# Two-layer token backbone with mixers, attention and sixteen routed experts

A Trainium2 kernel in Tile, and a series of changes to it. Each change is traced through the code, then its result is given.

The kernel takes 512 tokens through a first layer with mixers and sixteen experts, then the last 256 through attention and a second set of sixteen experts. Weights stream from DRAM in the order of `plan`: `feed` hands one over, and `pump` keeps loads running through a rotation of slots from the raw pools, the split pool and finally `xres[:, 0:2]`. In the last phase the experts run in eight pairs, with 64 token slots per expert, through aux banks, and the weighted results add up in the four acc banks of `total`, which the closing loop multiplies by the `g2` rows and adds to `xres`. A `tc.If` branch serves tokens beyond the 64 slots of an expert. Reads and writes of a tile are ordered as the code traces them, and a tile's slot is freed after its last access.

## The inputs

The reference program's inputs, by name, type and shape:

~~~text
x: float32 [1, 256, 1024]
c: float32 [1, 1024]
ctx: float32 [1, 256, 1024]
c_ctx: float32 [1024]
norm1: float32 [2, 1024]
norm2: float32 [2, 1024]
w_ada: float32 [2, 1024, 6144]
b_ada: float32 [2, 6144]
ev_w_in: float32 [1, 1024, 2592]
ev_conv_w: float32 [1, 4, 512]
ev_conv_b: float32 [1, 512]
ev_lru_wa: float32 [1, 2, 8, 64, 64]
ev_lru_ba: float32 [1, 2, 512]
ev_lru_wi: float32 [1, 2, 8, 64, 64]
ev_lru_bi: float32 [1, 2, 512]
ev_lru_lam: float32 [1, 2, 512]
ev_gla_wg: float32 [1, 2, 16, 256]
ev_gla_bg: float32 [1, 2, 256]
ev_gla_norm: float32 [1, 128]
ev_w_out: float32 [1, 1024, 1024]
od_w_qkv: float32 [1, 1024, 1536]
od_q_norm: float32 [1, 128]
od_k_norm: float32 [1, 128]
od_w_o: float32 [1, 1024, 1024]
moe_wg: float32 [2, 1024, 4]
moe_bg: float32 [2, 4]
moe_we: float32 [2, 1024, 16]
moe_be: float32 [2, 16]
moe_w1: float32 [2, 16, 1024, 512]
moe_w3: float32 [2, 16, 1024, 512]
moe_w2: float32 [2, 16, 512, 1024]
~~~

## The kernel

This version passes the check below. Parts that the changes do not touch are left out, as marked.

~~~python
from contextlib import ExitStack
import numpy as np
import concourse.bass as bass
import concourse.tile as tile
from concourse import mybir
from concourse._compat import with_exitstack
from concourse.masks import make_identity
F32 = mybir.dt.float32
F32R = mybir.dt.float32r
BF16 = mybir.dt.bfloat16
I32 = mybir.dt.int32
AF = mybir.ActivationFunctionType
ALU = mybir.AluOpType
AX = mybir.AxisListType
PSUM = bass.MemoryType.PSUM
DRAM = bass.MemoryType.DRAM
P = 128
D = 1024
KD = D // P
NTOK = 512
EPS = 1e-6
NE = 16
FAR = 16384.0
HEADS = 4
CH = 64
GELU_C = 0.7978845608028654
ADA_PER = 2
ADA_GAP = 8
N_TMP0 = 6
N_WIDE = 8
N_TMP1 = 16
N_RAW2 = 3
N_RAW4 = 2
X4 = 1
YB = 1
B1_ = 1
ATT_LAG = 2
N_ACC = 4
N_RAW = 4
N_SPLIT = 4
@with_exitstack
def backbone(ctx, tc, I, out, dbg=None):
    nc = tc.nc
    act, dve, pool, pe, sp = nc.scalar, nc.vector, nc.gpsimd, nc.tensor, nc.sync
    const = ctx.enter_context(tc.tile_pool(name="const", bufs=1))
    rt = ctx.enter_context(tc.tile_pool(name="rt", bufs=1))
    raw_p = ctx.enter_context(tc.tile_pool(name="raw", bufs=N_RAW))
    split_p = ctx.enter_context(tc.tile_pool(name="split", bufs=N_SPLIT))
    acc_p = ctx.enter_context(tc.tile_pool(name="acc", bufs=N_ACC, space=PSUM))
    aux_p = ctx.enter_context(tc.tile_pool(name="aux", bufs=3, space=PSUM))
    ada_p = ctx.enter_context(tc.tile_pool(name="ada", bufs=1, space=PSUM))
    dram = ctx.enter_context(tc.tile_pool(name="dram", bufs=1, space=DRAM))
    def D_(name, ap):
        if dbg is not None:
            dbg(name, ap)
    def acc():
        return acc_p.tile([P, 512], F32, tag="acc", name="acc")
    def aux():
        return aux_p.tile([P, 512], F32, tag="aux", name="aux")
    order, where = [], {}
    slots = [(raw_p, "raw")] * N_RAW
    def plan(key, src):
        where[key] = len(order)
        order.append((key, src))
    def plan_unit(name, w, b):
        for h in range(2):
            plan((name, b, h), w[b, :, h * 2048:(h + 1) * 2048])
    def ada_src(l, j, k):
        return I["w_ada"][l].rearrange("(p k) n -> p k n", k=KD)[:, k, j * 2048:(j + 1) * 2048]
    loaded = {}
    state = {"next": 0, "turn": 0, "high": True}
    class Pair:
        def __init__(self, *tiles):
            self.tiles = tiles
        def __getitem__(self, key):
            a, b = key[1].start, key[1].stop
            return self.tiles[a // 1024][:, a % 1024:(b - 1) % 1024 + 1]
    def pump(end):
        while state["next"] < min(len(order), end):
            k, src = order[state["next"]]
            state["turn"] %= len(slots)
            pl, tag = slots[state["turn"]]
            if not tag:
                r = pl
                sp.dma_start(r, src)
            elif pl is split_p:
                r = Pair(*(pl.tile([P, 1024], F32R, tag=t, name="raw").bitcast(F32) for t in ("hi", "lo")))
                for n in range(2):
                    sp.dma_start(r.tiles[n], src[:, n * 1024:(n + 1) * 1024])
            else:
                r = pl.tile([P, 2048], F32, tag=tag, name="raw")
                sp.dma_start(r, src)
            loaded[k] = r
            state["next"] += 1
            state["turn"] += 1
    def feed(key):
        state["fed"] = where[key]
        pump(state["fed"] + len(slots))
        return loaded.pop(key)
    def more_slots(pl, n):
        slots[state["turn"]:state["turn"]] = [(pl, "raw")] * n
        pump(state["fed"] + 1 + len(slots))
    ada_left = [(l, j, k) for l in range(2) for j in range(3) for k in range(KD)]
    for _ in range(KD):
        plan(("ada", *ada_left[0]), ada_src(*ada_left.pop(0)))
    a_plan = []
    for n, b in enumerate((0, 1, 2, 3, 4)):
        for h in range(2):
            plan(("w_in", b, h), I["w_in"][b, :, h * 2048:(h + 1) * 2048])
            for _ in range(0 if n == 0 else ADA_PER):
                plan(("ada", *ada_left[0]), ada_src(*ada_left.pop(0)))
    for b in range(2):
        for h in (1, 0):
            plan(("w_out", b, h), I["w_out"][b, :, h * 2048:(h + 1) * 2048])
    def plan_ada(n):
        for a in ada_left[:n]:
            plan(("ada", *a), ada_src(*a))
        del ada_left[:n]
    plan_ada(ADA_GAP)
    def w13(n, l, e, h):
        w = I[("w1", "w3")[n]][l, e].rearrange("(p k) n -> p (k n)", k=KD)
        plan((n, l, e, h), w[:, h * 2048:(h + 1) * 2048])
    def w2_(l, e, h):
        w = I["w2"][l, e].rearrange("(p k) n -> p (k n)", k=4)
        plan((2, l, e, h), w[:, h * 2048:(h + 1) * 2048])
# ... lines 126 to 148 left out
    ident = const.tile([P, P], F32, name="ident")
    make_identity(nc, ident)
    cv = const.tile([P, KD, 2], F32, name="cv")
    sp.dma_start(cv, I["cvec"])
    n1c = const.tile([P, 2, KD], F32, name="n1c")
    sp.dma_start(n1c, I["n1c"])
    mod = [const.tile([P, 512], F32, name=f"mod{l}") for l in range(2)]
    for l in range(2):
        sp.dma_start(mod[l], I["bada"][l])
    cT = const.tile([P, KD, 42], F32, name="cT")
    pool.memset(cT, 0.0)
    ce = const.tile([P, KD, 2], F32, name="ce")
    act.activation(ce, cv, AF.Exp, scale=-1.0)
# ... lines 162 to 164 left out
    half_neg = const.tile([P, 16], F32, name="half_neg")
    pool.memset(half_neg, -0.5)
    def rsqrt(dst, ssum, n, scale):
        v = const.tile([P, n], F32, tag="rs_v", name="rs_v", bufs=3)
        dve.tensor_scalar(v, ssum, scale, EPS, op0=ALU.mult, op1=ALU.add)
        rsqrt_of(dst, v, n)
    def rsqrt_of(dst, v, n):
        t = const.tile([P, n], F32, tag="rs_t", name="rs_t", bufs=3)
        pool.tensor_tensor(dst, v, half_neg[:, 0:n], op=ALU.pow)
        dve.tensor_tensor(t, dst, dst, op=ALU.mult)
        dve.scalar_tensor_tensor(t, t, -0.5, v, op0=ALU.mult, op1=ALU.mult)
        dve.scalar_tensor_tensor(dst, t, 1.5, dst, op0=ALU.add, op1=ALU.mult)
    ada_ps = {}
    def ada_step(l, j, k):
        if k == 0:
            ada_ps["ps"] = ada_p.tile([P, 512], F32, tag="ada", name="ada")
        ps, b = ada_ps["ps"], 3 * l + j
        r = feed(("ada", l, j, k))
        for c in range(4):
            pe.matmul(ps[32 * c:32 * c + 32, :], cT[:, k, 10 - 2 * b:42 - 2 * b], r[:, c * 512:(c + 1) * 512],
                      start=(k == 0), stop=(k == KD - 1))
        if k == KD - 1:
            dve.tensor_tensor(mod[l], ps, mod[l], op=ALU.add)
    ada_todo = [(l, j, k) for l in range(2) for j in range(3) for k in range(KD)]
    def ada_go(n):
        for _ in range(min(n, len(ada_todo))):
            ada_step(*ada_todo.pop(0))
    def ada_cols(l):
        ps = aux()
        for q in range(4):
            pe.transpose(ps[:, q * P:(q + 1) * P], mod[l][:, q * P:(q + 1) * P], ident)
        v = ps.rearrange("p (q c r) -> p q c r", q=4, c=4)
        r0 = 6 * l
        A1 = const.tile([P, KD, 2], F32, name=f"A1{l}")
        B1 = const.tile([P, KD, 2], F32, name=f"B1{l}")
# ... lines 200 to 205 left out
    def rows(alloc, i, b, m, c, row_alloc=None):
        t = alloc("modc")
        pool.dma_start(t.rearrange("(c r) n -> c r n", r=32)[c:c + 2, 0, :],
                       m.rearrange("(c r) n -> c r n", r=32)[c:c + 2, 2 * b + i, :])
        out_ = []
        for h in range(2):
            r = (row_alloc or alloc)("row")
            pool.partition_broadcast(r, t[32 * (c + h):32 * (c + h) + 1, :])
            out_.append(r)
        return out_
    def rows_pe(alloc, i, b, m, c):
        out_ = []
        for h in range(2):
            ps, r = aux(), alloc("row")
            n = 32 * (c + h) + 2 * b + i
            pe.matmul(ps, ident[:, n:n + 1].to_broadcast([P, P]), m, start=True, stop=True)
            act.activation(r, ps, AF.Copy)
            out_.append(r)
        return out_
    def carve(wide):
        left = []
        def take(name):
            if not left:
                w = wide(name)
                left.extend(w[:, m, :] for m in range(4))
            return left.pop(0)
        return take
    def scale2(alloc, l):
        n2 = alloc("n2")
        sp.dma_start(n2, I["n2rows"][l])
        dve.scalar_tensor_tensor(n2, mod[l], 1.0, n2, op0=ALU.add, op1=ALU.mult)
        return n2
    def split(src, on_act=True):
        hi = split_p.tile([P, 1024], F32R, tag="hi", name="whi")
        lo = split_p.tile([P, 1024], F32R, tag="lo", name="wlo")
        with ExitStack() as high:
            if state["high"]:
                high.enter_context(tc.high_priority())
            if on_act:
# ... lines 245 to 249 left out
    def mm3(ps, a, b, first, last):
        pe.matmul(ps, a[0], b[0], start=first, stop=False)
        pe.matmul(ps, a[0], b[1], start=False, stop=False)
        pe.matmul(ps, a[1], b[0], start=False, stop=last)
    pending = []
    def flush():
        todo = list(pending)
        pending.clear()
        for f in todo:
            f()
    def unit_cols(name, b, hT, done, tokens_still, tiles=range(4), halves=(0, 1), after=None, on_act=True,
                  by_tile=False):
        hh, hl = hT
        pss = {m: acc() for m in tiles}
        if by_tile:
            parts = []
# ... lines 266 to 296 left out
    xres = const.tile([P, 4, D], F32, name="xres")
    def norm_T(hp, wide):
        ss = const.tile([P, 4], F32, name="ss1")
        rs = const.tile([P, 4], F32, name="rs1")
        hhi = hp.tile([P, KD, NTOK], F32R, tag="hhi", name="hhi")
        hlo = hp.tile([P, KD, NTOK], F32R, tag="hlo", name="hlo")
        for t in range(4):
            jk = split_p.tile([P, D], F32R, tag="hi", name="jk")
# ... lines 305 to 327 left out
    rwt = rt.tile([P, 2, KD, 20], F32, name="rwt")
    rbt = rt.tile([P, 2, 20], F32, name="rbt")
    pri = rt.tile([P, 4], F32, name="pri")
    tri = rt.tile([P, 2, P], BF16, name="tri")
    iota = rt.tile([P, P], F32, name="iota")
    tid = rt.tile([P, 4], F32, name="tid")
    def load_router():
        sp.dma_start(rwt, I["rw"])
        sp.dma_start(rbt, I["rb"])
        sp.dma_start(pri, I["pri"])
        sp.dma_start(iota, I["iota"])
        sp.dma_start(tid, I["tid"])
        pool.memset(tri, 1.0)
        pool.affine_select(tri[:, 0, :], tri[:, 0, :], pattern=[[1, P]], compare_op=ALU.is_gt, fill=0.0,
                           base=0, channel_multiplier=-1)
    h2d = {l: dram.tile([(4, 2)[l] * P, D], F32, name=f"h2d{l}") for l in range(2)}
    yd = {l: dram.tile([2 * (4, 2)[l] * P, D], F32, name=f"yd{l}") for l in range(2)}
    def fetch_moe(l, d4, t, NT):
        ys = d4("ya"), d4("yb")
        for k, y in enumerate(ys):
            sp.dma_start(y, yd[l][(k * NT + t) * P:(k * NT + t + 1) * P, :])
        return ys
    def add_moe(l, ys, t, NT, g2):
        ya, yb = ys
        pool.tensor_tensor(ya, ya, yb, op=ALU.add)
        for n in range(2):
            sl = slice(n * 512, (n + 1) * 512)
            x = xres[:, 4 - NT + t, sl]
            dve.tensor_tensor(ya[:, sl], ya[:, sl], g2[n], op=ALU.mult)
            dve.tensor_tensor(x, x, ya[:, sl], op=ALU.add)
    class Route:
        pass
    ssq = rt.tile([P, 4, 2], F32, name="ssq")
    def square(t, n, jk):
        act.activation(jk, xres[:, t, n * 512:(n + 1) * 512], AF.Square, accum_out=ssq[:, t, n:n + 1])
        if n == 0:
            dve.tensor_scalar(ssq[:, t, 0:1], ssq[:, t, 0:1], 1.0 / D, EPS, op0=ALU.mult, op1=ALU.add)
        else:
            dve.scalar_tensor_tensor(ssq[:, t, 1:2], ssq[:, t, 1:2], 1.0 / D, ssq[:, t, 0:1],
                                     op0=ALU.mult, op1=ALU.add)
    def mod2(l, wide, tmp, streams):
        n2 = scale2(tmp, l)
        A2, B2 = {}, {}
        cut = carve(wide) if wide else tmp
        for i in streams:
            A2[i] = rows(tmp, i, 3 * l + 2, n2, 0, cut)
        for i in streams:
            B2[i] = rows(tmp, i, 3 * l + 1, mod[l], 2, cut)
        return A2, B2
    def route(l, NT, tmp, stream, h2_of, AB):
        R = Route()
        t0 = 4 - NT
        A2, B2 = AB
        pl = ada_p.tile([P, 512], F32, tag="ada", name="pl") if l else acc()
        R.h2 = {}
        def tile_(t):
            i = stream(t)
            x = xres[:, t0 + t, :]
            rs = rt.tile([P, 1], F32, tag=f"r2{t}", name="r2")
# ... lines 387 to 408 left out
        R.tile, R.logits = tile_, logits
        R.finish = lambda: route_end(R, l, NT, pl)
        return R
    def route_end(R, l, NT, pl):
        NTK = NT * P
        def st(name, *shape):
            return rt.tile([P, NT, *shape], F32, tag=name, name=name)
# ... lines 416 to 419 left out
        def bc(a, n=4):
            return a.to_broadcast([P, NT, n])
        def first_max(x, nm):
            m, eq, km, oh = st(nm + "m", 1), st(nm + "e", 4), st(nm + "k", 1), st(nm + "o", 4)
            dve.tensor_reduce(m, x, axis=AX.X, op=ALU.max)
            dve.tensor_tensor(eq, x, bc(m), op=ALU.is_equal)
            dve.tensor_tensor(eq, eq, pri3, op=ALU.mult)
            dve.tensor_reduce(km, eq, axis=AX.X, op=ALU.max)
            dve.tensor_tensor(oh, pri3, bc(km), op=ALU.is_equal)
            return m, oh
# ... lines 430 to 441 left out
        M = [st(f"M{k}", 4, 4) for k in range(2)]
# ... lines 443 to 446 left out
        M = [m.rearrange("p t g e -> p t (g e)") for m in M]
        Mb = rt.tile([P, NT, NE], BF16, tag="Mb", name="Mb")
# ... lines 449 to 465 left out
        cnt = rt.tile([P, 1], F32, tag="cnt", name="cnt")
        R.cnt = rt.tile([P, 1], I32, tag="cnti", name="cnti")
        dve.tensor_reduce(cnt, pp[:, 64:64 + NE], axis=AX.X, op=ALU.max)
        dve.tensor_copy(R.cnt, cnt)
        def prepare():
# ... lines 471 to 473 left out
            for k in range(2):
                dve.tensor_tensor(tp_, M[k], pos, op=ALU.mult)
                dve.tensor_reduce(R.pk[k], tp_, axis=AX.X, op=ALU.add)
                v = rt.tile([P, NT, 3, NE], F32, tag=f"vals{k}", name=f"vals{k}")
                row = rt.tile([P, NT], F32, tag=f"dst{k}", name=f"dst{k}")
                dve.tensor_scalar(row, tid[:, 0:NT], float(k * NTK), None, op0=ALU.add)
                for n, s in enumerate((tid[:, 0:NT], row, wq[k].rearrange("p t o -> p (t o)"))):
                    dve.tensor_tensor(v[:, :, n, :], M[k], s.unsqueeze(2).to_broadcast([P, NT, NE]), op=ALU.mult)
                R.vals.append(v)
        def tables(base, nm):
            ps = aux()
            for n in range(2 * NT):
                t, k = n // 2, n % 2
                oh = rt.tile([P, P], F32, tag="oh", name="oh", bufs=2)
                dve.tensor_scalar(oh, iota, float(base), R.pk[k][:, t, :], op0=ALU.add, op1=ALU.is_equal)
                pe.matmul(ps[:, 0:48], oh, R.vals[k][:, t].rearrange("p a e -> p (a e)"),
                          start=(n == 0), stop=(n == 2 * NT - 1))
            w = rt.tile([P, NE], F32, tag=nm + "w", name=nm + "w")
            ix = rt.tile([P, 2 * NE], I32, tag=nm + "i", name=nm + "i")
            far = rt.tile([P, 2 * NE], F32, tag=nm + "f", name=nm + "f")
            dve.tensor_scalar(far, ps[:, 0:32], 0.0, FAR, op0=ALU.is_equal, op1=ALU.mult)
            dve.scalar_tensor_tensor(far, ps[:, 0:32], -1.0, far, op0=ALU.add, op1=ALU.add)
            dve.tensor_copy(ix, far)
            dve.tensor_copy(w, ps[:, 32:48])
            return ix, w
        R.M, R.pos, R.wq, R.prepare, R.tables = M, pos, wq, prepare, tables
        return R
    def gather(l, dst, idx):
        n = h2d[l].shape[0]
        pool.indirect_dma_start(out=dst, out_offset=None, in_=h2d[l],
                                in_offset=bass.IndirectOffsetOnAxis(ap=idx, axis=0),
                                bounds_check=n - 1, oob_is_err=False)
    def scatter(l, idx, src):
        n = yd[l].shape[0]
        pool.indirect_dma_start(out=yd[l], out_offset=bass.IndirectOffsetOnAxis(ap=idx, axis=0),
                                in_=src, in_offset=None, bounds_check=n - 1, oob_is_err=False)
    def spare(l, wk, d4, e, jx, jw, nb=2):
        ci = wk.tile([P, 2], I32, tag="ci", name="ci")
        cw = wk.tile([P, 1], F32, tag="cw", name="cw")
        dve.tensor_copy(ci[:, 0:1], jx[:, bass.ds(e, 1)])
        dve.tensor_copy(ci[:, 1:2], jx[:, bass.ds(e + NE, 1)])
        dve.tensor_copy(cw, jw[:, bass.ds(e, 1)])
        xg = d4("xgv")
        pool.memset(xg, 0.0)
        gather(l, xg, ci[:, 0:1])
        xT = d4("xTv")
        for hf in range(2):
            ps = aux()
            for kk in range(4):
                k = 4 * hf + kk
                pe.transpose(ps[:, kk * P:(kk + 1) * P], xg[:, k * P:(k + 1) * P], ident)
            act.activation(xT[:, hf * 512:(hf + 1) * 512], ps, AF.Copy)
        he = wk.tile([P, 4, P], F32, tag="he", name="hev", bufs=nb)
        for m in range(4):
            ps = aux()
            for n, w in enumerate((I["w1"], I["w3"])):
                wt = d4("wv")
                src = w[l, bass.ds(e, 1)].rearrange("o (p k) n -> (o p) k n", k=KD)
                sp.dma_start(wt.rearrange("p (k n) -> p k n", k=KD), src[:, :, m * P:(m + 1) * P])
                for k in range(KD):
                    pe.matmul(ps[:, n * P:(n + 1) * P], xT[:, k * P:(k + 1) * P], wt[:, k * P:(k + 1) * P],
                              start=(k == 0), stop=(k == KD - 1))
            sl = wk.tile([P, 512], F32, tag="sl", name="slv", bufs=nb)
            act.activation(sl[:, 0:P], ps[:, 0:P], AF.Silu)
            dve.tensor_tensor(he[:, m, :], sl[:, 0:P], ps[:, P:2 * P], op=ALU.mult)
        ps = aux()
        for k in range(4):
            pe.transpose(ps[:, k * P:(k + 1) * P], he[:, k, :], ident)
        hT = wk.tile([P, 512], F32, tag="sl", name="hTv", bufs=nb)
        act.activation(hT, ps, AF.Copy)
        y = d4("yv")
        for m in range(4):
            wt = d4("wv")
            src = I["w2"][l, bass.ds(e, 1)].rearrange("o (k p) n -> (o p) k n", p=P)
            sp.dma_start(wt.rearrange("p (k n) -> p k n", k=4), src[:, :, m * 256:(m + 1) * 256])
            ps = aux()
            for k in range(4):
                pe.matmul(ps[:, 0:256], hT[:, k * P:(k + 1) * P], wt[:, k * 256:(k + 1) * 256],
                          start=(k == 0), stop=(k == 3))
            act.activation(y[:, m * 256:(m + 1) * 256], ps[:, 0:256], AF.Copy, scale=cw)
        scatter(l, ci[:, 1:2], y)
# ... lines 555 to 558 left out
    hp = pa.enter_context(tc.tile_pool(name="hp", bufs=1))
    tp = pa.enter_context(tc.tile_pool(name="tp", bufs=N_TMP0))
    wp = pa.enter_context(tc.tile_pool(name="wp", bufs=N_WIDE))
    def tmp(name="t"):
        return tp.tile([P, 512], F32, tag="t", name=name)
    def wide(name="w"):
        return wp.tile([P, 4, 512], F32, tag="w", name=name)
    hT = norm_T(hp, wide)
    pcol = const.tile([P, 4, 12], F32, name="pcol")
# ... lines 568 to 570 left out
    hb = const.tile([P, 4, 4], F32, name="hb")
    dve.tensor_scalar(hb, pcol[:, :, 5:9], 0.5, None, op0=ALU.mult)
    lam = pcol[:, :, 9:11]
    sp4, nsp4, e_, w_, w2s, s_ = (const.tile([P, 4, 2], F32, name=f"lam{n}") for n in range(6))
# ... lines 575 to 590 left out
    def take_xa(m, ps):
        act.activation(xa[:, m, :], ps, AF.Copy)
        v, o = (x[:, m, :].rearrange("p (s n) -> p s n", s=2) for x in (xa, u))
        dve.tensor_scalar(o, v, pcol[:, m, 2:3], pcol[:, m, 4:5], op0=ALU.mult, op1=ALU.add)
        for j in (0, 1, 3):
            a, b = max(0, 2 - j), 256 - max(0, j - 2)
            dve.scalar_tensor_tensor(o[:, :, a:b], v[:, :, a + j - 2:b + j - 2], pcol[:, m, j:j + 1], o[:, :, a:b],
                                     op0=ALU.mult, op1=ALU.add)
# ... lines 599 to 628 left out
    gbc = const.tile([P, 2, 2], F32, name="gbc")
    sp.dma_start(gbc, I["gbc"])
    gnb = const.tile([P, P], F32, name="gnb")
    sp.dma_start(gnb, I["gnb"])
    msk = const.tile([P, 2, P], I32, name="msk")
    sp.dma_start(msk, I["gmask"])
    wlr = hp.tile([P, KD, 32], F32, name="wlr")
# ... lines 636 to 645 left out
    def take_qk(m, ps):
        with tc.high_priority():
            act.activation(qk[:, m, :], ps, AF.Copy)
# ... lines 649 to 680 left out
    dec = const.tile([P, 4, 8], F32, name="dec")
# ... lines 682 to 695 left out
    def take_v(m, ps):
        with tc.high_priority():
            act.activation(vt[:, m, :], ps, AF.Copy)
# ... lines 699 to 705 left out
    S = {}
    for d in range(2):
        seq = list(range(8)) if d == 0 else [3, 2, 1, 0, 7, 6, 5, 4]
        for ct in range(2):
            n4 = 2 * d + ct
            dsb = [aux(), aux()]
            for c in seq[:-1]:
                pr, t = c % 2, c // 2
                row = slice(pr * CH, (pr + 1) * CH)
                for hp_ in range(2):
                    h = 2 * ct + hp_
                    pe.matmul(dsb[pr][hp_ * CH:(hp_ + 1) * CH, t * P:(t + 1) * P],
                              kdT[row, n4, t * P + hp_ * CH:t * P + (hp_ + 1) * CH],
                              vt[row, t, h * P:(h + 1) * P], start=True, stop=True)
            st = xres[:, n4, :].rearrange("p (c e) -> p c e", c=8)
            for n, c in enumerate(seq[:-1]):
# ... lines 722 to 730 left out
    def take_r(m, ps):
        th = sg[:, m, :]
        act.activation(th, ps, AF.Tanh, scale=0.5)
        dve.scalar_tensor_tensor(th, th, 1.0, ps, op0=ALU.add, op1=ALU.mult)
        th3 = th.rearrange("p (h e) -> p h e", h=4)
        dve.scalar_tensor_tensor(th3, th3, 0.5, gnb.unsqueeze(1).to_broadcast([P, 4, P]),
                                 op0=ALU.mult, op1=ALU.mult)
    unit_cols("w_in", 3, hT, take_r, True, after=lambda: ada_go(ADA_PER))
    oss = const.tile([P, 16], F32, name="oss")
    ors = const.tile([P, 16], F32, name="ors")
    ob = wide("ob")
    half = [slice(pr * CH, (pr + 1) * CH) for pr in range(2)]
    for tpr in range(2):
        at = {}
        for d in range(2):
            ps = [aux(), aux()]
            for ti in range(2):
                tok = slice((2 * tpr + ti) * P, (2 * tpr + ti + 1) * P)
                for ct in range(2):
                    for pr, row in enumerate(half):
                        pe.matmul(ps[pr][:, (2 * ti + ct) * P:(2 * ti + ct + 1) * P],
                                  kg[row, 2 * d + ct, tok], qg[row, 2 * d + ct, tok], start=True, stop=True)
            for pr in range(2):
                a = at[d, pr] = tmp("at")
                pool.memset(a, 0.0)
                dve.copy_predicated(a.rearrange("p (n i) -> p n i", n=4),
                                    msk[:, d:d + 1, :].to_broadcast([P, 4, P]),
                                    ps[pr].rearrange("p (n i) -> p n i", n=4))
        ps = [aux(), aux()]
        for ti in range(2):
            t = 2 * tpr + ti
            for ct in range(2):
# ... lines 763 to 768 left out
                for cp in range(2):
                    c = 2 * t + cp
                    dirs = [d for d in range(2) if c != (0, 3)[d]]
                    for d in dirs:
                        for pr, row in enumerate(half):
                            pe.matmul(ps[pr][half[cp], reg], qg[row, 2 * d + ct, c * CH:(c + 1) * CH],
                                      S[d, ct][row, c, :], start=False, stop=(d == dirs[-1]))
        for pr in range(2):
            o, jk = ob[:, 2 * tpr + pr, :], tmp("jk")
# ... lines 778 to 784 left out
    mhi = hp.tile([P, KD, NTOK], F32R, tag="hhi", name="mhi")
    mlo = hp.tile([P, KD, NTOK], F32R, tag="hlo", name="mlo")
# ... lines 787 to 796 left out
    def take_ga(m, ps):
        x2, x3 = tmp("ga2"), tmp("ga3")
        act.activation(x2, ps, AF.Square)
        dve.tensor_scalar(x2, x2, 0.044715, 1.0, op0=ALU.mult, op1=ALU.add)
        dve.tensor_tensor(x3, x2, ps, op=ALU.mult)
        act.activation(x3, x3, AF.Tanh, scale=GELU_C)
        dve.scalar_tensor_tensor(x3, x3, 1.0, ps, op0=ALU.add, op1=ALU.mult)
        dve.scalar_tensor_tensor(ya[:, m, :], x3, 0.5, ya[:, m, :], op0=ALU.mult, op1=ALU.mult)
    unit_cols("w_in", 4, hT, take_ga, False, after=lambda: ada_go(ADA_PER))
    for b in range(4):
        ps = aux()
# ... lines 808 to 815 left out
    for t in range(4):
        src = I["ctx"] if t < 2 else I["x"]
        pool.dma_start(xres[:, t, :], src[(t % 2) * P:(t % 2 + 1) * P, :])
    cut = carve(wide)
    g1 = [rows(tmp, i, 1, mod[0], 0, cut) for i in range(2)]
    AB = mod2(0, wide, tmp, (0, 1))
    h2x = {}
    def h2_of(t):
        if t % 2 == 0:
            h2x[t // 2] = wide("h2x").rearrange("p m n -> p (m n)").rearrange("p (t d) -> p t d", t=2)
        return h2x[t // 2][:, t % 2, :]
    for n in range(2):
        if n == 1:
            R = route(0, 4, tmp, lambda t: int(t < 2), h2_of, AB)
        def add_res(t, ps, n=n):
            y = tmp("y")
            sl = slice(n * 512, (n + 1) * 512)
            dve.tensor_tensor(y, ps, g1[int(t < 2)][n], op=ALU.mult)
            dve.tensor_tensor(xres[:, t, sl], xres[:, t, sl], y, op=ALU.add)
            square(t, n, y)
            if n == 1:
                R.tile(t)
                pending.append(lambda: R.logits(t))
        unit_cols("w_out", n, (mhi, mlo), add_res, True, halves=(1, 0), by_tile=(n == 1))
    ada_go(ADA_GAP)
# ... lines 841 to 845 left out
    raw2_p = ctx.enter_context(tc.tile_pool(name="raw2", bufs=N_RAW2, side="right", reuse_waits="tile"))
    more_slots(raw2_p, N_RAW2)
    pm = ExitStack()
    wk = pm.enter_context(tc.tile_pool(name="wk", bufs=2, reuse_waits="tile"))
    def d4(name):
        return wk.tile([P, D], F32, tag="d4", name=name, bufs=9)
    R.prepare()
    ix, wgt = R.tables(0, "t0")
    def rowt(name):
        return wk.tile([P, 512], F32, tag="g2", name=name, bufs=4)
    xs, hs = {}, {}
    y_junk = [wk.tile([P, 512], F32, name=f"jk{n}", bufs=1) for n in range(2)]
    def prep_x(e):
        xg = d4("xg")
        if e < 5:
            pool.memset(xg, 0.0)
        gather(0, xg, ix[:, e:e + 1])
        xh = wk.tile([P, KD, P], F32R, tag="xh", name="xh")
        xl = wk.tile([P, KD, P], F32R, tag="xl", name="xl")
# ... lines 865 to 873 left out
    def hidden(e, n, h):
        if h == 0:
            hs[e, n] = acc()
        raw = feed((n, 0, e, h))
        xh, xl = xs[e]
        for q in range(2):
            wh, wl = split(raw[:, q * 1024:(q + 1) * 1024])
            for kk in range(2):
                k = 4 * h + 2 * q + kk
                mm3(hs[e, n], (xh[:, k, :], xl[:, k, :]), [x[:, kk * 512:(kk + 1) * 512] for x in (wh, wl)],
                    k == 0, k == KD - 1)
    state["high"] = False
    back = wk.tile([P, 512], F32, name="back", bufs=1)
    def last_tokens():
        v = [rt.tile([P, 4, 1], F32, tag=f"lt{n}", name="lt") for n in range(4)]
# ... lines 889 to 897 left out
        for t in range(4):
            ow = rt.tile([P, P], F32, tag="oh", name="ow", bufs=2)
# ... lines 900 to 911 left out
    for e in range(NE):
        hidden(e, 0, 1)
        state["high"] = True
        sl = wk.tile([P, 512], F32, tag="sl", name="sl")
        act.activation(sl, hs[e, 0], AF.Silu)
# ... lines 917 to 920 left out
        he = wk.tile([P, 4, P], F32, tag="he", name="he")
        dve.tensor_tensor(he.rearrange("q k p -> q p k"), sl.rearrange("q (p k) -> q p k", k=4),
                          hs[e, 1].rearrange("q (p k) -> q p k", k=4), op=ALU.mult)
        ps = aux()
        for k in range(4):
            pe.transpose(ps[:, k * P:(k + 1) * P], he[:, k, :], ident)
        hh = wk.tile([P, 512], F32R, tag="hh", name="hh")
        hl = wk.tile([P, 512], F32R, tag="hl", name="hl")
        act.activation(hh, ps, AF.Copy)
        dve.tensor_tensor(hl, ps, hh.bitcast(F32), op=ALU.subtract)
        if e + 1 < NE:
            hidden(e + 1, 0, 0)
        py = [acc(), acc()]
        for h in range(2):
            raw = feed((2, 0, e, h))
# ... lines 936 to 947 left out
        if e == 4:
            g2 = [rows_pe(rowt, i, 2, mod[0], 2) for i in range(2)]
        if e < NE - 1:
            y = d4("y")
# ... lines 952 to 954 left out
    for t in range(4):
        add_moe(0, parts[t], t, 4, g2[int(t < 2)])
    for i, tiles in ((1, (0, 1)), (0, (2, 3))):
        y = d4("yl")
        for n in range(2):
            dve.tensor_tensor(y[:, n * 512:(n + 1) * 512], py[n], g2[i][n], op=ALU.mult)
        for t in tiles:
            for n in range(2):
                sl = slice(n * 512, (n + 1) * 512)
                ps = (acc, aux)[n]()
                pe.matmul(ps, back[:, t * P:(t + 1) * P], y[:, sl], start=True, stop=True)
                dve.tensor_tensor(xres[:, t, sl], xres[:, t, sl], ps, op=ALU.add)
# ... lines 967 to 972 left out
    hp1 = pb.enter_context(tc.tile_pool(name="hp1", bufs=1, reuse_waits="tile"))
    px = ExitStack()
    xp = px.enter_context(tc.tile_pool(name="xn", bufs=4, reuse_waits="tile"))
    rope = hp1.tile([P, 2, 2, 64], F32, name="rope")
    act.dma_start(rope, I["rope"])
    qkn = hp1.tile([P, 2, P], F32, name="qkn")
    act.dma_start(qkn, I["qkn"])
    raw3_p = ctx.enter_context(tc.tile_pool(name="raw3", bufs=2, side="right", reuse_waits="tile"))
    hs1 = [[pl.tile([P, KD, 256], F32R, tag=(t, "raw")[n], name="h1") for n, pl in enumerate((hp1, raw3_p))]
           for t in ("hhi", "hlo")]
    A1, B1 = A1B1
    for s, tiles in ((1, (0, 1)), (0, (2, 3))):
        xn = {}
        for t in tiles:
            rs = rt.tile([P, 1], F32, tag=f"r1{t}", name="r1")
            rsqrt_of(rs, ssq[:, t, 1:2], 1)
            xn[t] = xp.tile([P, D], F32, tag="xn", name="xn")
            dve.tensor_scalar(xn[t], xres[:, t, :], rs, None, op0=ALU.mult)
        for k2 in range(0, KD, 2):
# ... lines 992 to 996 left out
            for k in (k2, k2 + 1):
                v = xp.tile([P, 256], F32, tag="v", name="v")
# ... lines 999 to 1004 left out
        def __init__(self, tiles):
            self.tiles = tiles
        def __getitem__(self, key):
            _, k, t = key
            return self.tiles[t.start // 256][:, k, t.start % 256:(t.stop - 1) % 256 + 1]
    hT = [Tokens(x) for x in hs1]
    px.close()
    tp1 = pb.enter_context(tc.tile_pool(name="tp1", bufs=N_TMP1, reuse_waits="tile"))
    def tmp1(name="t"):
        return tp1.tile([P, 512], F32, tag="t", name=name)
    def heads(raw, w, n, t):
        hs_ = hp1.tile([P, n], F32, tag="hs", name="hs", bufs=4)
        rs = hp1.tile([P, n], F32, tag="hr", name="hr", bufs=4)
# ... lines 1018 to 1034 left out
        dve.tensor_tensor(a4[:, :, 1, :], x1, si, op=ALU.mult)
        pool.tensor_tensor(b4[:, :, 0, :], x2, si, op=ALU.mult)
        pool.tensor_tensor(b4[:, :, 1, :], x2, co, op=ALU.mult)
        dve.tensor_tensor(z4[:, :, 0, :], a4[:, :, 0, :], b4[:, :, 0, :], op=ALU.subtract)
        dve.tensor_tensor(z4[:, :, 1, :], a4[:, :, 1, :], b4[:, :, 1, :], op=ALU.add)
        return z
    kT = hp1.tile([P, 2, 512], F32, name="kT")
    vv = hp1.tile([P, 4, 256], F32, name="vv")
    def take_kv(t, ps):
        act.activation(vv[:, t, :], ps[:, 256:512], AF.Copy)
        z = heads(ps[:, 0:256], 1, 2, t)
        def turn():
            pt = aux()
            for g in range(2):
                pe.transpose(pt[:, g * P:(g + 1) * P], z[:, g * P:(g + 1) * P], ident)
            act.activation(kT[:, :, t * P:(t + 1) * P], pt[:, 0:256].rearrange("p (g n) -> p g n", g=2), AF.Copy)
        pending.append(turn)
    unit_cols("w_qkv", 2, hT, take_kv, True, by_tile=True)
    qT = {}
    def take_q(b):
        def f(t, ps):
            z = heads(ps, 0, 4, t)
            def turn():
                pt = aux()
                for h in range(4):
                    pe.transpose(pt[:, h * P:(h + 1) * P], z[:, h * P:(h + 1) * P], ident)
                qT[b, t] = hp1.tile([P, 512], F32, name=f"qT{b}{t}")
                act.activation(qT[b, t], pt, AF.Copy)
            pending.append(turn)
        return f
# ... lines 1065 to 1069 left out
    ohi = hp1.tile([P, KD, 256], F32R, tag="hhi", name="ohi")
    olo = hp1.tile([P, KD, 256], F32R, tag="hlo", name="olo")
    SC = float(P) ** -0.5
    prob, pT = {}, {}
    def scores(h, t):
        ps = acc()
        pe.matmul(ps, qT[h // 4, t][:, (h % 4) * P:(h % 4 + 1) * P], kT[:, h // 4, :], start=True, stop=True)
        mx = hp1.tile([P, 1], F32, tag="mx", name="mx", bufs=4)
        sm = hp1.tile([P, 1], F32, tag="sm", name="sm", bufs=4)
# ... lines 1079 to 1084 left out
    def values(h, t):
# ... lines 1086 to 1094 left out
        if t == 3:
            def out_():
                po = acc()
                q = pT.pop(h)
                for k in range(4):
                    pe.matmul(po[:, 0:256], vv[:, k, g * P:(g + 1) * P], q[k // 2][:, (k % 2) * 256:(k % 2 + 1) * 256],
                              start=(k == 0), stop=(k == 3))
                act.activation(ohi[:, h, :], po[:, 0:256], AF.Copy)
                dve.tensor_tensor(olo[:, h, :], po[:, 0:256], ohi[:, h, :].bitcast(F32), op=ALU.subtract)
# ... lines 1104 to 1107 left out
    for n, it in enumerate(items):
        if n + ATT_LAG < len(items):
            scores(*items[n + ATT_LAG])
        flush()
        values(*it)
        ada_go(1)
        if n == KD:
            g1 = rows(tmp1, 0, 4, mod[1], 0)
            AB = mod2(1, None, tmp1, (0,))
    flush()
    for n in range(2):
        if n == 1:
            R = route(1, 2, tmp1, lambda t: 0, lambda t: xres[:, t, :], AB)
        def add_res1(t, ps, n=n):
# ... lines 1122 to 1126 left out
            if n == 1:
                R.tile(t)
                pending.append(lambda: R.logits(t))
        unit_cols("w_o", n, (ohi, olo), add_res1, True, (0, 1), by_tile=True)
    flush()
    R.finish()
    pb.close()
    raw4_p = ctx.enter_context(tc.tile_pool(name="raw4", bufs=N_RAW4, side="right", reuse_waits="tile"))
    more_slots(raw4_p, N_RAW4)
    more_slots(split_p, N_SPLIT)
    pm = ExitStack()
    wk0 = pm.enter_context(tc.tile_pool(name="wk0", bufs=1, reuse_waits="tile"))
    HC = P // 2
    def rowt1(name):
        return wk0.tile([P, 512], F32, tag="g2", name=name, bufs=2)
    h2s = [wk0.tile([P, 2, D], F32R, name=f"h2{n}") for n in ("hi", "lo")]
    for t in range(2):
        act.activation(h2s[0][:, t, :], R.h2[t], AF.Copy)
        pool.tensor_tensor(h2s[1][:, t, :], R.h2[t], h2s[0][:, t, :].bitcast(F32), op=ALU.subtract)
    g2 = rows_pe(rowt1, 0, 5, mod[1], 2)
    rv = nc.values_load(R.cnt[0:1, 0:1], min_val=0, max_val=2 * P)
    with tc.If(rv > HC):
        ws = ExitStack()
        wk = ws.enter_context(tc.tile_pool(name="wks", bufs=2, reuse_waits="tile"))
        def d4b(name):
            return wk.tile([P, D], F32, tag="d4", name=name, bufs=4)
        z = d4b("z")
        pool.memset(z, 0.0)
        for t in range(4):
            pool.dma_start(yd[1][t * P:(t + 1) * P, :], z)
        for t in range(2):
            pool.dma_start(h2d[1][t * P:(t + 1) * P, :], R.h2[t])
        R.prepare()
        for base in range(HC, 2 * P, P):
            jx, jw = R.tables(base, "tv")
            with tc.For_i(0, NE, 1) as e:
                spare(1, wk, d4b, e, jx, jw)
        for t in range(2):
            add_moe(1, fetch_moe(1, d4b, t, 2), t, 2, g2)
        ws.close()
    wk = pm.enter_context(tc.tile_pool(name="wk1", bufs=1, reuse_waits="tile"))
    slots[state["turn"]:state["turn"]] = [(xres[:, 0:2, :].rearrange("p t d -> p (t d)"), "")]
    mt = rt.tile([P, 2, NE], F32, name="mt")
    pm_ = rt.tile([P, 2, NE], F32, name="pm_")
    wt = rt.tile([P, 2, NE], F32, name="wt")
    tw = rt.tile([P, 2, NE], F32, name="tw")
    dve.tensor_tensor(mt, R.M[0], R.M[1], op=ALU.add)
    dve.scalar_tensor_tensor(pm_, R.pos, 1.0, mt, op0=ALU.add, op1=ALU.mult)
    dve.tensor_scalar(pm_, pm_, -1.0, None, op0=ALU.add)
    for k in range(2):
        dst = wt if k == 0 else tw
        dve.tensor_tensor(dst, R.M[k], R.wq[k].to_broadcast([P, 2, NE]), op=ALU.mult)
    dve.tensor_tensor(wt, wt, tw, op=ALU.add)
    xT, OH = {}, {}
    def gather_quad(q):
        x = wk.tile([P, KD, 2 * P], F32, tag="x4", name="x4", bufs=X4)
        es = slice(4 * q, 4 * q + 4)
        oh = OH[q] = wk.tile([P, 2, 4, HC], F32R, tag="oh", name="oh")
        for t in range(2):
            dve.tensor_tensor(oh[:, t], iota[:, 0:HC].unsqueeze(1).to_broadcast([P, 4, HC]),
                              pm_[:, t, es].unsqueeze(2).to_broadcast([P, 4, HC]), op=ALU.is_equal)
        for k2 in range(0, KD, 2):
            ps = ada_p.tile([P, 512], F32, tag="ada", name="gat")
            for k in (k2, k2 + 1):
                for t in range(2):
                    for n in range(2):
                        pe.matmul(ps[:, (k - k2) * 256:(k - k2 + 1) * 256], h2s[n][:, t, k * P:(k + 1) * P],
                                  oh[:, t].rearrange("p e s -> p (e s)"), start=(t + n == 0), stop=(t + n == 2))
            act.activation(x[:, k2:k2 + 2, :].rearrange("p k n -> p (k n)"), ps, AF.Copy)
        for o in range(2):
            xT[2 * q + o] = x[:, :, o * P:(o + 1) * P]
    def weigh_pair(p):
        ow, es = wk.tile([P, 2, 2, HC], F32, tag="ow", name="ow", bufs=2), slice(2 * p, 2 * p + 2)
        for t in range(2):
            pool.tensor_tensor(ow[:, t], OH[p // 2][:, t, 2 * (p % 2):2 * (p % 2) + 2, :].bitcast(F32),
                               wt[:, t, es].unsqueeze(2).to_broadcast([P, 2, HC]), op=ALU.mult)
        return ow
    total = [[acc() for n in range(2)] for t in range(2)]
    gather_quad(0)
    def both(ps, p, lhsT, raws, sl, first, last):
        for o in range(2):
            pe.matmul(ps[o * HC:(o + 1) * HC, :], lhsT[:, o * HC:(o + 1) * HC], raws[o][:, sl], start=first, stop=last)
    for p in range(NE // 2):
        ow = weigh_pair(p)
        ps_ = [aux(), aux()]
# ... lines 1212 to 1217 left out
        sl = wk.tile([P, 512], F32, tag="sl", name="sl", bufs=B1_)
        act.activation(sl, ps_[0], AF.Silu)
        he = wk.tile([P, 4, P], F32, tag="he", name="he", bufs=B1_)
        dve.tensor_tensor(he.rearrange("q k p -> q p k"), sl.rearrange("q (p k) -> q p k", k=4),
                          ps_[1].rearrange("q (p k) -> q p k", k=4), op=ALU.mult)
        ps = ada_p.tile([P, 512], F32, tag="ada", name="heT")
        for k in range(4):
            pe.transpose(ps[:, k * P:(k + 1) * P], he[:, k, :], ident)
        hT_ = wk.tile([P, 512], F32, tag="hT", name="hT", bufs=B1_)
        act.activation(hT_, ps, AF.Copy)
        ps = ada_p.tile([P, 512], F32, tag="ada", name="cT")
        for t in range(2):
            pe.transpose(ps[:, t * P:(t + 1) * P], ow[:, t].rearrange("p e s -> p (e s)"), ident)
        ct_ = wk.tile([P, 256], F32, tag="ct", name="ct")
        act.activation(ct_, ps[:, 0:256], AF.Copy)
        if p % 2 and p + 1 < NE // 2:
            gather_quad((p + 1) // 2)
        py = [aux(), aux()]
        for h in range(2):
            raws = [feed((2, 1, 2 * p + o, h)) for o in range(2)]
            for kk in range(2):
                k = 2 * h + kk
                for n in range(2):
                    both(py[n], p, hT_[:, k * P:(k + 1) * P], raws,
                         slice(kk * D + n * 512, kk * D + (n + 1) * 512), k == 0, k == 3)
        y = wk.tile([P, D], F32, tag="y", name="y", bufs=YB)
        for n in range(2):
            dve.tensor_copy(y[:, n * 512:(n + 1) * 512], py[n])
        for n in range(2):
            for t in range(2):
                pe.matmul(total[t][n], ct_[:, t * P:(t + 1) * P], y[:, n * 512:(n + 1) * 512],
                          start=(p == 0), stop=(p == NE // 2 - 1))
    for t in range(2):
        for n in range(2):
            sl = slice(n * 512, (n + 1) * 512)
            y = wk.tile([P, 512], F32, tag="sl", name="yo", bufs=B1_)
            x = xres[:, 2 + t, sl]
            dve.tensor_tensor(y, total[t][n], g2[n], op=ALU.mult)
            dve.tensor_tensor(x, x, y, op=ALU.add)
            sp.dma_start(out[0, t * P:(t + 1) * P, sl], x)
    pm.close()
_OUT_SHAPE = (1, 256, 1024)
def _layout(i):
    f = {}
    f["x"] = i["x"].reshape(256, D)
# ... lines 1263 to 1277 left out
    def units(w, cols):
        w = w.reshape(KD, P, -1).transpose(1, 0, 2)
        return np.stack([w[:, :, c:c + 512].reshape(P, KD * 512) for c in cols])
# ... lines 1281 to 1325 left out
def kernel(**inputs):
# ... lines 1327 to 1330 left out
    aps = {k: nc.dram_tensor(f"in_{k}_dram", v.shape, mybir.dt.from_np(v.dtype), kind="ExternalInput").ap()
           for k, v in feeds.items()}
    out = nc.dram_tensor("out_0_dram", _OUT_SHAPE, F32, kind="ExternalOutput").ap()
# ... lines 1334 to 1338 left out
~~~

## The check

Each version is built for the chip and then run in the instruction-level simulator with its race detector on. The run must end, and the outputs must be finite and agree with the reference within bounds. A version can fail by a data race (a PSUM bank conflict among them), a semaphore race, a deadlock, NaN or inf, wrong values, a read of memory that it has not written, or a refusal by the build. The simulator fills memory that was never written with NaN and refuses most reads of bytes that still belong to an earlier tile. Tile gives a tile its slot at its first write; tiles of one tag take their slots in the order in which the code first writes them, while other ready work may be reordered; a deadlock over slots is found when the kernel is built.

## Change 1, to the kernel above

~~~diff
--- before.py
+++ after.py
@@ -30,7 +30,7 @@
 N_WIDE = 8
 N_TMP1 = 16
 N_RAW2 = 3
-N_RAW4 = 2
+N_RAW4 = 3
 X4 = 1
 YB = 1
 B1_ = 1
@@ -80,6 +80,8 @@
             k, src = order[state["next"]]
             state["turn"] %= len(slots)
             pl, tag = slots[state["turn"]]
+            if not tag and state["next"] - len(slots) >= state["fed"] - 1:
+                break
             if not tag:
                 r = pl
                 sp.dma_start(r, src)
@@ -1138,12 +1140,11 @@
     wk0 = pm.enter_context(tc.tile_pool(name="wk0", bufs=1, reuse_waits="tile"))
     HC = P // 2
     def rowt1(name):
-        return wk0.tile([P, 512], F32, tag="g2", name=name, bufs=2)
+        return wk.tile([P, 512], F32, tag="g2", name=name, bufs=2)
     h2s = [wk0.tile([P, 2, D], F32R, name=f"h2{n}") for n in ("hi", "lo")]
     for t in range(2):
         act.activation(h2s[0][:, t, :], R.h2[t], AF.Copy)
         pool.tensor_tensor(h2s[1][:, t, :], R.h2[t], h2s[0][:, t, :].bitcast(F32), op=ALU.subtract)
-    g2 = rows_pe(rowt1, 0, 5, mod[1], 2)
     rv = nc.values_load(R.cnt[0:1, 0:1], min_val=0, max_val=2 * P)
     with tc.If(rv > HC):
         ws = ExitStack()
@@ -1161,6 +1162,7 @@
             jx, jw = R.tables(base, "tv")
             with tc.For_i(0, NE, 1) as e:
                 spare(1, wk, d4b, e, jx, jw)
+        g2 = rows_pe(lambda name: wk.tile([P, 512], F32, tag=("he", "sl")[name == "row"], name=name), 0, 5, mod[1], 2)
         for t in range(2):
             add_moe(1, fetch_moe(1, d4b, t, 2), t, 2, g2)
         ws.close()
@@ -1178,7 +1180,7 @@
         dve.tensor_tensor(dst, R.M[k], R.wq[k].to_broadcast([P, 2, NE]), op=ALU.mult)
     dve.tensor_tensor(wt, wt, tw, op=ALU.add)
     xT, OH = {}, {}
-    def gather_quad(q):
+    def gather_quad(q, bank):
         x = wk.tile([P, KD, 2 * P], F32, tag="x4", name="x4", bufs=X4)
         es = slice(4 * q, 4 * q + 4)
         oh = OH[q] = wk.tile([P, 2, 4, HC], F32R, tag="oh", name="oh")
@@ -1186,7 +1188,7 @@
             dve.tensor_tensor(oh[:, t], iota[:, 0:HC].unsqueeze(1).to_broadcast([P, 4, HC]),
                               pm_[:, t, es].unsqueeze(2).to_broadcast([P, 4, HC]), op=ALU.is_equal)
         for k2 in range(0, KD, 2):
-            ps = ada_p.tile([P, 512], F32, tag="ada", name="gat")
+            ps = bank()
             for k in (k2, k2 + 1):
                 for t in range(2):
                     for n in range(2):
@@ -1201,8 +1203,10 @@
             pool.tensor_tensor(ow[:, t], OH[p // 2][:, t, 2 * (p % 2):2 * (p % 2) + 2, :].bitcast(F32),
                                wt[:, t, es].unsqueeze(2).to_broadcast([P, 2, HC]), op=ALU.mult)
         return ow
+    def bank1():
+        return ada_p.tile([P, 512], F32, tag="ada", name="gat")
+    gather_quad(0, acc)
     total = [[acc() for n in range(2)] for t in range(2)]
-    gather_quad(0)
     def both(ps, p, lhsT, raws, sl, first, last):
         for o in range(2):
             pe.matmul(ps[o * HC:(o + 1) * HC, :], lhsT[:, o * HC:(o + 1) * HC], raws[o][:, sl], start=first, stop=last)
@@ -1231,13 +1235,15 @@
         ct_ = wk.tile([P, 256], F32, tag="ct", name="ct")
         act.activation(ct_, ps[:, 0:256], AF.Copy)
         if p % 2 and p + 1 < NE // 2:
-            gather_quad((p + 1) // 2)
+            gather_quad((p + 1) // 2, bank1)
+        if p == 4:
+            g2 = rows_pe(rowt1, 0, 5, mod[1], 2)
         py = [aux(), aux()]
         for h in range(2):
             raws = [feed((2, 1, 2 * p + o, h)) for o in range(2)]
-            for kk in range(2):
-                k = 2 * h + kk
-                for n in range(2):
+            for n in range(2):
+                for kk in range(2):
+                    k = 2 * h + kk
                     both(py[n], p, hT_[:, k * P:(k + 1) * P], raws,
                          slice(kk * D + n * 512, kk * D + (n + 1) * 512), k == 0, k == 3)
         y = wk.tile([P, D], F32, tag="y", name="y", bufs=YB)
@@ -1247,13 +1253,13 @@
             for t in range(2):
                 pe.matmul(total[t][n], ct_[:, t * P:(t + 1) * P], y[:, n * 512:(n + 1) * 512],
                           start=(p == 0), stop=(p == NE // 2 - 1))
-    for t in range(2):
-        for n in range(2):
+    for n in range(2):
+        for t in range(2):
             sl = slice(n * 512, (n + 1) * 512)
-            y = wk.tile([P, 512], F32, tag="sl", name="yo", bufs=B1_)
+            y = wk.tile([P, 512], F32, tag=("sl", "he")[t], name="yo")
             x = xres[:, 2 + t, sl]
             dve.tensor_tensor(y, total[t][n], g2[n], op=ALU.mult)
-            dve.tensor_tensor(x, x, y, op=ALU.add)
+            pool.tensor_tensor(x, x, y, op=ALU.add)
             sp.dma_start(out[0, t * P:(t + 1) * P, sl], x)
     pm.close()
 _OUT_SHAPE = (1, 256, 1024)
~~~

The change adds a third raw4 slot, makes pump stop at the xres slot under a condition, computes g2 in the tc.If body and again at p == 4, and reworks gather banks and closing loops. Two things are to be checked: whether each refill of xres[:, 0:2] follows its earlier weights' matmuls, and whether the closing loop's g2 is held and written on either path.

With three raw4 slots the rotation has 17 entries: 4 raw, 3 raw2, 2 raw3, 3 raw4, 4 split pairs and xres. Each load advances `turn` by one, so item `next` replaces item `next - 17`. The break holds the xres load back until that item is `fed - 2` or earlier. Weights are fed in pairs with `both` after the second, so only `fed` and `fed - 1` can still lack traced matmuls. Each refill therefore follows its predecessor's reads, and later feeds resume it.

The rows made in the branch fill the two sl slots of wks and are read by `add_moe` there. At `p == 4`, outside the branch, `rowt1` finds `wk` bound to wk1; two g2 slots are written on either path, and no later tile takes that tag.

`gather_quad(0, acc)` is copied out before `total` takes the four acc slots. raw2 24, raw3 16, raw4 24, wk0 16 and wk1 27 KiB make 107, under the 109 that hp, tp and wp occupy in the first phase.

Verdict: it passes the check.

Result: the version passed the check.

## Change 2, on top of change 1

~~~diff
--- before.py
+++ after.py
@@ -1140,7 +1140,7 @@
     wk0 = pm.enter_context(tc.tile_pool(name="wk0", bufs=1, reuse_waits="tile"))
     HC = P // 2
     def rowt1(name):
-        return wk.tile([P, 512], F32, tag="g2", name=name, bufs=2)
+        return wk0.tile([P, 512], F32, tag="g2", name=name, bufs=2)
     h2s = [wk0.tile([P, 2, D], F32R, name=f"h2{n}") for n in ("hi", "lo")]
     for t in range(2):
         act.activation(h2s[0][:, t, :], R.h2[t], AF.Copy)
@@ -1241,9 +1241,9 @@
         py = [aux(), aux()]
         for h in range(2):
             raws = [feed((2, 1, 2 * p + o, h)) for o in range(2)]
-            for n in range(2):
-                for kk in range(2):
-                    k = 2 * h + kk
+            for kk in range(2):
+                k = 2 * h + kk
+                for n in range(2):
                     both(py[n], p, hT_[:, k * P:(k + 1) * P], raws,
                          slice(kk * D + n * 512, kk * D + (n + 1) * 512), k == 0, k == 3)
         y = wk.tile([P, D], F32, tag="y", name="y", bufs=YB)
@@ -1253,13 +1253,13 @@
             for t in range(2):
                 pe.matmul(total[t][n], ct_[:, t * P:(t + 1) * P], y[:, n * 512:(n + 1) * 512],
                           start=(p == 0), stop=(p == NE // 2 - 1))
-    for n in range(2):
-        for t in range(2):
+    for t in range(2):
+        for n in range(2):
             sl = slice(n * 512, (n + 1) * 512)
-            y = wk.tile([P, 512], F32, tag=("sl", "he")[t], name="yo")
+            y = wk.tile([P, 512], F32, tag="sl", name="yo", bufs=B1_)
             x = xres[:, 2 + t, sl]
             dve.tensor_tensor(y, total[t][n], g2[n], op=ALU.mult)
-            pool.tensor_tensor(x, x, y, op=ALU.add)
+            dve.tensor_tensor(x, x, y, op=ALU.add)
             sp.dma_start(out[0, t * P:(t + 1) * P, sl], x)
     pm.close()
 _OUT_SHAPE = (1, 256, 1024)
~~~

The change moves the g2 tiles of rowt1 from wk1 back to wk0, and restores the earlier order of the py matmuls and the earlier closing loop. Two things are to be checked: whether the g2 rows written at p == 4 stay held in wk0 until the closing multiplies, and whether SBUF has room for wk0 with both g2 slots beside wks and three raw4 slots.

`rowt1` now takes tag g2 from wk0 with `bufs=2`, and its only call is at `p == 4`, since the branch uses its own lambda on wks. `rows_pe` makes two rows, one per slot, and no other tile has that tag. wk0 is entered in `pm`, which closes after the last multiply. The call stands outside the `tc.If`, so both rows are written on either path and held until `total[t][n]` has been multiplied by `g2[n]`. Its two aux banks are each freed by an ACT copy, so `py` gets its banks.

wk0 holds h2hi 8, h2lo 8 and g2 4, or 20 KiB. wks has d4 16, he 4, sl 4 and 0.125 of small tiles; wk1 needs 23 on the same space. With raw2 24, raw3 16 and raw4 24 the peak is 108.125 KiB. The first phase holds hp 33, tp 12 and wp 64, or 109, beside the same const, rt, raw and split pools, so there is room.

Each `py[n]` still runs k from 0 to 3, and the single sl slot of `y` is freed by the add before the next multiply writes it.

Verdict: it passes the check.

Result: the version passed the check.

## Change 3, to the kernel above

~~~diff
--- before.py
+++ after.py
@@ -30,7 +30,7 @@
 N_WIDE = 8
 N_TMP1 = 16
 N_RAW2 = 3
-N_RAW4 = 2
+N_RAW4 = 3
 X4 = 1
 YB = 1
 B1_ = 1
~~~

The change raises N_RAW4 from 2 to 3, so raw4 and the rotation of weight slots each gain one entry. Two things are to be checked: whether pump issues each refill of xres[:, 0:2] only after the matmuls that read its previous weights, fed in pairs, and whether SBUF has room for the third raw4 tile beside wk0 and wks.

Before xres joins, the rotation counts 4 raw, 3 raw2, 2 raw3, 3 raw4 and 4 split pairs, or 16. `more_slots` has loaded 16 items past the last fed one. Numbering the 96 expert weights from 0, xres therefore first receives item 16, then, with 17 entries, items 33, 50, 67 and 84.

A feed of item i pumps through item i + 16, so feeding item 17 issues item 33 into xres. Items 16 and 17 are one pair: both feeds run before `both` reads `raws[0]`. The xres entry has no tag, so `pump` takes no new tile and simply calls `sp.dma_start(r, src)` on the same bytes. The matmuls traced afterwards are ordered behind that DMA and multiply by item 33's weights instead of item 16's. Feeding item 51 does the same to item 50. With 12 feeds per pair, these belong to experts 2 and 8.

Room is not the fault: raw2 24, raw3 16, raw4 24, wk0 20 and wks 24.125 make 108.125 KiB, under the 109 of hp, tp and wp. Nothing races, but the two experts' tokens come out wrong.

Verdict: it gives wrong values.

Result: the version gave wrong values.

~~~text
output 0 (1, 256, 1024): relative error 3.005e-02 (under 2e-2 is asked for); farthest at (0, 7, 631): 0.2599218785762787 for -0.7787827253341675
~~~

## Change 4, to the kernel above

~~~diff
--- before.py
+++ after.py
@@ -1235,9 +1235,9 @@
         py = [aux(), aux()]
         for h in range(2):
             raws = [feed((2, 1, 2 * p + o, h)) for o in range(2)]
-            for kk in range(2):
-                k = 2 * h + kk
-                for n in range(2):
+            for n in range(2):
+                for kk in range(2):
+                    k = 2 * h + kk
                     both(py[n], p, hT_[:, k * P:(k + 1) * P], raws,
                          slice(kk * D + n * 512, kk * D + (n + 1) * 512), k == 0, k == 3)
         y = wk.tile([P, D], F32, tag="y", name="y", bufs=YB)
@@ -1247,13 +1247,13 @@
             for t in range(2):
                 pe.matmul(total[t][n], ct_[:, t * P:(t + 1) * P], y[:, n * 512:(n + 1) * 512],
                           start=(p == 0), stop=(p == NE // 2 - 1))
-    for t in range(2):
-        for n in range(2):
+    for n in range(2):
+        for t in range(2):
             sl = slice(n * 512, (n + 1) * 512)
-            y = wk.tile([P, 512], F32, tag="sl", name="yo", bufs=B1_)
+            y = wk.tile([P, 512], F32, tag=("sl", "he")[t], name="yo")
             x = xres[:, 2 + t, sl]
             dve.tensor_tensor(y, total[t][n], g2[n], op=ALU.mult)
-            dve.tensor_tensor(x, x, y, op=ALU.add)
+            pool.tensor_tensor(x, x, y, op=ALU.add)
             sp.dma_start(out[0, t * P:(t + 1) * P, sl], x)
     pm.close()
 _OUT_SHAPE = (1, 256, 1024)
~~~

The change makes n the outer loop of the py matmuls, reorders the closing loop, gives its y tiles the tags sl and he, and moves the final add to the Pool engine. Two things are to be checked: whether each half of py[n] still starts at k == 0 and sums all four products, and whether every y keeps its slot until the Pool add has read it.

For h = 0 the PE now issues k = 0 and 1 into `py[0]`, then k = 0 and 1 into `py[1]`; for h = 1 it issues k = 2 and 3 into each. Every `py[n]` still gets k = 0 first, with `start`, and k = 3 last. Each is an aux tile of 512 fp32, one whole bank. The Trainium skill, "PSUM — Partial Sum Buffer", says a starting matmul clears the bits of its bank only on the 32-partition quadrants it writes. The halves o = 0 and 1 cover 64 partitions, two quadrants each, so neither start touches the other's sum. The slice `kk * D + n * 512` still matches block k of `hT_`, so all four products are added.

The closing tiles take sl, he, sl, he, one 2 KiB slot each. Pair 7's holders were read before `total` was complete. The third multiply must wait until the first Pool add has read sl, and that add needs only its own `y` and `x`, so nothing circles. Both operands are in SBUF, DVE alone reads `total`, and each output DMA follows the add that writes its slice.

Verdict: it passes the check.

Result: the version passed the check.
